# A change to a kernel

A Trainium2 kernel in raw Bass for eight cores. Each change is traced through the code before it is run; then its result is given, and at the end why.

## The inputs

From the reference program:

~~~python
D_MODEL = 2048
BATCH = 16
SEQ = 256
DEPTH = 1
DEC_BATCH = 4
DEC_SEQ = 2048
PAST_LEN = 512
GRID_W = 64
N_HEADS_A = 16
HEAD_DIM_A = 64
WIDTH_A = N_HEADS_A * HEAD_DIM_A
NA_ROWS = 8
NA_COLS = 16
N_GROUPS_B = 8
GROUP_DIM_B = 128
WIDTH_B = N_GROUPS_B * GROUP_DIM_B
CHUNK = 128
MIX_WIDTH = WIDTH_A + WIDTH_B
IN_WIDTH = 3 * WIDTH_A + 2 * WIDTH_B
D_FF = 5632
N_MOD = 9
EPS = 1e-6
Q_BLOCK = 128
NEG_INF = -1e30
def setup_inputs(seed: int = 0) -> dict:
    key = jax.random.key(seed)
    ks = jax.random.split(key, 26)
    f32 = jnp.float32
    D, L = D_MODEL, DEPTH
    def nrm(k, shape, s):
        return jax.random.normal(k, shape, f32) * s
    def gain(k, shape):
        return 1.0 + 0.01 * jax.random.normal(k, shape, f32)
    return {
        "x_prompt": nrm(ks[0], (BATCH, SEQ, D), 1.0),
        "x_sample": nrm(ks[1], (DEC_BATCH, DEC_SEQ, D), 1.0),
        "cache_k": nrm(ks[2], (DEC_BATCH, L, PAST_LEN, N_HEADS_A, HEAD_DIM_A), 1.0),
        "cache_v": nrm(ks[3], (DEC_BATCH, L, PAST_LEN, N_HEADS_A, HEAD_DIM_A), 1.0),
        "c": nrm(ks[4], (DEC_BATCH, D), 1.0),
        "c_ctx": nrm(ks[5], (D,), 1.0),
        "w_ada": nrm(ks[6], (L, D, N_MOD * D), 0.1 * D ** -0.5),
        "b_ada": nrm(ks[7], (L, N_MOD * D), 0.01),
        "ffn1_norm": gain(ks[8], (L, D)),
        "ffn1_w_gate": nrm(ks[9], (L, D, D_FF), D ** -0.5),
        "ffn1_w_up": nrm(ks[10], (L, D, D_FF), D ** -0.5),
        "ffn1_w_down": nrm(ks[11], (L, D_FF, D), D_FF ** -0.5),
        "mix_norm": gain(ks[12], (L, D)),
        "w_in": nrm(ks[13], (L, D, IN_WIDTH), D ** -0.5),
        "rpb": nrm(ks[14], (L, N_HEADS_A, 2 * NA_ROWS - 1, 2 * NA_COLS - 1), 0.1),
        "gmlp_norm": gain(ks[15], (L, WIDTH_B)),
        "w_s": nrm(ks[16], (L, N_GROUPS_B, CHUNK, CHUNK), CHUNK ** -0.5),
        "b_s": gain(ks[17], (L, N_GROUPS_B, CHUNK)),
        "out_norm_a": gain(ks[18], (L, WIDTH_A)),
        "out_norm_b": gain(ks[19], (L, WIDTH_B)),
        "w_out": nrm(ks[20], (L, MIX_WIDTH, D), MIX_WIDTH ** -0.5),
        "ffn2_norm": gain(ks[21], (L, D)),
        "ffn2_w_gate": nrm(ks[22], (L, D, D_FF), D ** -0.5),
        "ffn2_w_up": nrm(ks[23], (L, D, D_FF), D ** -0.5),
        "ffn2_w_down": nrm(ks[24], (L, D_FF, D), D_FF ** -0.5),
        "final_norm": gain(ks[25], (D,)),
    }
~~~

## The kernel

This version passes the check below. Parts that the changes do not touch are left out, as marked.

~~~python
import contextlib
import numpy as np
import concourse.bass as bass
import concourse.mybir as mybir
from concourse.bass_utils import run_bass_kernel_spmd
F32 = mybir.dt.float32
BF16 = mybir.dt.bfloat16
AF = mybir.ActivationFunctionType
ALU = mybir.AluOpType
AX = mybir.AxisListType
D = 2048
DFF = 5632
NFG = 22
# ... lines 14 to 17 left out
X0, H0, G0, WD0, A0, G1, T0 = 4, 84, 124, 148, 164, 172, 196
WSLAB = [4, 5, 6, 7, 12, 13, 14, 15, 16, 17, 18, 19, 8, 9, 10, 11, 0, 1, 2, 3]
LOCAL = {0: [(0, 0, 5), (2, 0, 7), (4, 0, 7), (6, 0, 7), (8, 4, 7), (10, 6, 7)],
         1: [(4, 8, 9), (6, 8, 11), (8, 8, 13), (10, 8, 15), (12, 8, 15), (14, 10, 15), (16, 12, 15), (18, 14, 15)]}
# ... lines 22 to 27 stand in the diff
    def __init__(self, sem, step, at):
        self.sem = sem
        self.step = step
        self.value = 0
        self.at = at
    def up(self, key):
        self.value += self.step
        self.at[key] = self.value
        return self.sem, self.step
# ... lines 37 to 52 left out
    def wait_ge(self, sig, key):
        value = 1 if self.first else sig.at[key]
        if self.first or self.met.get(sig, 0) < value:
            self.met[sig] = value
            self.h.wait_ge(sig.sem, value)
class Group:
    pass
def weave(main, *sides):
    state = [[gen, start, start, every, 0] for gen, start, every in sides]
    m = 0
    for _ in main:
        for s in state:
            while s[0] is not None and s[1] <= m:
                if next(s[0], "end") == "end":
                    s[0] = None
                s[4] += 1
                s[1] = s[2] + s[4] * s[3]
        m += 1
    for s in state:
        if s[0] is not None:
            for _ in s[0]:
                pass
# ... lines 75 to 145 left out
        ev.st = ev.side = None
# ... lines 147 to 153 left out
        ev.bank = g.turn_bank % 8
# ... lines 155 to 219 left out
class Builder:
    def __init__(self, tables):
# ... lines 222 to 226 left out
        def din(name, shape):
            return dt(name, list(shape), F32, kind="ExternalInput").ap()
        def dout(name, shape):
            return dt(name, list(shape), F32, kind="ExternalOutput").ap()
        self.xp = din("xp", [512, D])
        self.xs = din("xs", [1280, D])
        self.ck = din("ck", [512, 1024])
        self.cv = din("cv", [512, 1024])
        self.cvec = din("cvec", [128, 32])
        self.w_ada = din("w_ada", [72, 128, 4096])
        self.b_ada = din("b_ada_fm", [128, 144])
        self.gains = din("gains", [128, 64])
        self.gains_mix = din("gains_mix", [128, 16])
        self.gnorm_bc = din("gnorm_bc", [128, 1024])
        self.bs_bc = din("bs_bc", [128, 1024])
        self.w_sT = din("w_sT", [128, 1024])
        self.bs_bc_s = din("bs_bc_s", [128, 1024])
        self.w_sT_s = din("w_sT_s", [128, 1024])
        self.w1g = din("w1g", [2 * NFG, 128, 2048])
        self.w1u = din("w1u", [2 * NFG, 128, 2048])
        self.w1d = din("w1d", [NFG, 128, 4096])
        self.w2g = din("w2g", [2 * NFG, 128, 2048])
        self.w2u = din("w2u", [2 * NFG, 128, 2048])
# ... lines 250 to 255 stand in the diff
        self.ys = dout("ys", [1024, D])
        self.sk = dout("sk", [512, 1024])
        self.sv = dout("sv", [512, 1024])
# ... lines 259 to 261 left out
    def f32(self, kb, n):
        off = int(kb * 256)
        assert off * 4 == kb * 1024 and off + n <= WORDS, (kb, n)
        return self.arena[:, off:off + n]
# ... lines 266 to 269 left out
    def bank(self, b, n=512):
        return self.ps[:, b * 512:b * 512 + n]
# ... lines 272 to 283 left out
    def layout(self):
        f32, b16 = self.f32, self.b16
        self.ident = f32(0, 128)
# ... lines 287 to 289 left out
        self.gains_t = f32(2.5, 64).rearrange("p (k c) -> p k c", k=4)
# ... lines 291 to 306 left out
        self.n1 = self.site("n1", None, [f32(T0, 512), f32(T0 + 2, 512), f32(T0 + 4, 256)],
                            [f32(T0 + 5, 512), f32(T0 + 7, 512)], D)
# ... lines 309 to 345 left out
        self.p1 = self.site("p1", None, [self.rstdP], [f32(A0, 512), f32(A0 + 2, 512)], D)
        self.p1.sets = (0, 0)
        self.F1P = self.ffn("f1p", 1, [self.tp1], G1, A0, (self.w1g, self.w1u, self.w1d), 1, "tanh", 1)
        self.p2 = self.site("p2", [b16(T0 + k, 512) for k in range(4)], [f32(T0 + 4, 512)],
                            [f32(A0, 512), f32(A0 + 2, 512)], D)
# ... lines 351 to 391 left out
        self.s3 = self.site("s3", [b16(T0 + k, 512) for k in range(4)], [f32(T0 + 4, 512), f32(T0 + 6, 512)],
                            [f32(116, 512), f32(118, 512)], D)
# ... lines 394 to 398 left out
        self.p3 = self.site("p3", [b16(T0 + k, 512) for k in range(4)], [f32(T0 + 8, 512)],
                            [f32(T0 + 4, 512), f32(T0 + 6, 512)], D)
        self.p3.sets = (3, 6)
        self.F2 = self.ffn("f2", 2, self.s2 + [self.tp2], G0, 116, (self.w2g, self.w2u, self.w2d), 4, "silu", 1)
# ... lines 403 to 409 stand in the diff
        F.name, F.which, F.tiles, F.weights, F.gk, F.mode, F.lead = name, which, tiles, weights, gk, mode, lead
        F.units = [(fg, t) for fg in range(NFG) for t in range(len(tiles))]
        F.wg = [self.b16(gkb + 4 * k, 2048).rearrange("p (c f) -> p c f", c=16) for k in range(3)]
# ... lines 413 to 443 left out
    def sp_program(self, e):
        S = self.S
        for name, dst, src in (
            ("c_ident", self.ident, self.identd),
            ("c_cvec", self.cvec_t, self.cvec),
            ("c_small", self.gains_t, self.gains.rearrange("p (k c) -> p k c", k=4)),
# ... lines 450 to 489 left out
        for ev in g.stores:
            e.wait_ge(S("mx_ev_" + ev.st), ("P", ev.i, "st"))
# ... lines 492 to 500 left out
        for k in range(8):
            e.h.dma_start(out=self.xS2[:, 2 * k:2 * k + 2, :], in_=self.xscr[:, 2 * k:2 * k + 2, :]).then_inc(*S("xs_in%d" % k, True).up("all"))
        e.wait_ge(S("n_hm"), ("mp", 1, 0, 7))
# ... lines 504 to 514 stand in the diff
        for k in (9, 10, 11):
            e.wait_ge(S("y_out%d" % (k % 3), True), k)
    def sp_eb(self, e, k):
        S = self.S
        hd, part = divmod(k, 2)
# ... lines 520 to 522 left out
    def sp_prompt_in(self, e):
        S = self.S
        e.wait_ge(S("n_h"), ("n1", "s2", 15))
        for k in range(9):
            if k < 8:
                ts, half = divmod(k, 2)
# ... lines 529 to 531 left out
            if k:
                ts, half = divmod(k - 1, 2)
# ... lines 534 to 537 left out
    def pool_program(self, e):
        S = self.S
# ... lines 540 to 551 left out
        weave(self.pool_ffn(e, F, self.GS), (self.pool_ada_side(e), 1, 5.5), (self.pool_ada_rest(e), 50, 16.5))
# ... lines 553 to 569 left out
        weave(self.pool_ffn(e, F, self.GP), (self.pool_prefetch(e), 300, 1))
# ... lines 571 to 576 left out
        F = self.F2
# ... lines 578 to 593 left out
        self.pool_wo(e, 15)
        e.wait_ge(S("mo_mm"), self.mo_key(15))
        self.pool_wd(e, F, 0, None)
# ... lines 597 to 602 stand in the diff
        done = {ev.si: ev.i for ev in g.plan if ev.last_of_slab and ev.si is not None}
        if g.isS:
            kb = [ev.i for ev in g.plan if ev.kind == "kb"][-1]
# ... lines 606 to 608 left out
        S = self.S
# ... lines 610 to 616 left out
        S = self.S
# ... lines 618 to 621 left out
        S = self.S
# ... lines 623 to 628 left out
        S = self.S
# ... lines 630 to 638 left out
        S = self.S
# ... lines 640 to 646 left out
    def pool_gu(self, e, F, up, hc, after):
        S = self.S
        if after is not None:
# ... lines 650 to 653 left out
    def pool_wd(self, e, F, fg, after):
        S = self.S
        if after is not None:
            e.wait_ge(S("mx_mm"), after)
        e.h.dma_start(out=F.wd[fg % 2], in_=F.weights[2][fg].rearrange("p (fc d) -> p fc d", fc=2)).then_inc(
            *S("%s_wd%d" % (F.name, fg % 2), True).up(fg))
    def pool_ffn(self, e, F, nxt):
        S, f = self.S, F.name
        nt = len(F.tiles)
        for what, u, i in ffn_order(len(F.units), F.lead):
            if what == "mark":
                yield
                continue
            fg, t = F.units[u]
            if t != nt - 1:
                continue
            if what == "dn" and i == 15:
                e.wait_ge(S("fd_mm"), (f, u, 15))
                if fg + 2 < NFG:
                    self.pool_wd(e, F, fg + 2, None)
                elif nxt is not None:
                    self.pool_slab(e, nxt, fg + 2 - NFG + 3)
            elif what == "gu" and i % 16 == 15:
                for fc, up in ([(0, 0), (0, 1), (1, 0), (1, 1)] if u == 0 else [(i // 32, i // 16 % 2)]):
                    if u == 0 and i < 63:
                        continue
                    hc = 2 * fg + fc
                    if hc + 3 < 2 * NFG:
                        e.wait_ge(S("fu_mm" if up else "fg_mm"), (f, u, fc))
                        self.pool_gu(e, F, up, hc + 3, None)
    def pe_program(self, e):
        S = self.S
# ... lines 686 to 694 left out
        weave(self.pe_ffn(e, self.F1S), (self.pe_ada_side(e), 1, 5.5), (self.pe_ada_rest(e), 50, 16.5), (self.pe_prompt_in(e), 60, 35))
        e.wait_ge(S("fd_acc"), ("f1s", len(self.F1S.units) - 1, 15))
# ... lines 697 to 701 left out
        weave(self.pe_ffn(e, self.F1P), (self.pe_attn_s(e), 0, 1.6))
        e.wait_ge(S("fd_acc"), ("f1p", len(self.F1P.units) - 1, 15))
# ... lines 704 to 708 left out
        weave(self.pe_mixout(e, "S", self.s2, self.ms, 0, self.s3, (2, 3)), (self.pe_attn_p(e), 0, 2.5))
        run(self.pe_mixout(e, "P", [self.tp2], self.mp, 8, self.p3, (5,)))
        e.wait_ge(S("mo_acc"), ("P", 15, 0))
        for t in ("s0", "s1"):
            e.wait_ge(S("n_rstd"), ("s3", t))
        N = len(self.F2.units)
        weave(self.pe_ffn(e, self.F2), (self.pe_out(e, 0), 16 * (N - 1) + 5, 0.6), (self.pe_out(e, 1), 16 * N + 6, 0.7))
        run(self.pe_out(e, 2))
    def pe_x_in(self, e, ts):
        S = self.S
        e.wait_ge(S("x_in%d" % (ts % 3), True), ts)
        for q in range(4):
            k = 4 * ts + q
            if k >= 6:
                e.wait_ge(S("x_ev_act" if q % 2 == 0 else "x_ev_dve"), divmod(k - 6, 4))
            for r in range(4):
                dc = 4 * q + r
                mm = e.h.transpose(self.bank(XBANKS[k % 6])[:, r * 128:(r + 1) * 128], self.stage[ts % 3][:, dc * 128:(dc + 1) * 128], self.ident)
            mm.then_inc(*S("x_tr").up((ts, q)))
    def pe_norm1(self, e, t):
        S = self.S
# ... lines 730 to 733 left out
        for gr in range(4):
            e.wait_ge(S("n_sq"), ("n1", t, gr))
            for r in range(4):
                mm = e.h.matmul(self.bank(7, n), lhsT=self.onesb, rhs=self.sq4[gr % 2][:, r, 0:n],
                                start=gr == 0 and r == 0, stop=gr == 3 and r == 3)
            mm.then_inc(*S("n_sum").up(("n1", t, gr)))
    def pe_ada(self, e, a):
        S = self.S
# ... lines 742 to 746 left out
        for cc in range(2):
            j = 2 * ADA[a] + cc
            for dc in range(16):
                mm = e.h.matmul(self.bank(4)[:, 2 * j:2 * j + 2], lhsT=self.ada_slabs[a % 3][:, dc, cc * 128:(cc + 1) * 128],
                                rhs=self.scT[:, 2 * dc:2 * dc + 2], start=dc == 0, stop=dc == 15)
        mm.then_inc(*S("ada_mm").up(a))
# ... lines 753 to 760 left out
    def pe_prompt_in(self, e):
        S = self.S
        for k in range(9):
# ... lines 764 to 771 left out
            for c in range(8):
                mm = e.h.transpose(self.bank(5 + c // 4)[:, (c % 4) * 128:(c % 4 + 1) * 128], self.pstage[:, c * 128:(c + 1) * 128], self.ident)
            mm.then_inc(*S("pp_tr").up(k))
# ... lines 775 to 778 left out
    def pe_prompt_sum(self, e, k, part):
        S = self.S
# ... lines 781 to 784 left out
        for c in range(4):
            mm = e.h.matmul(self.bank(7)[:, ts * 128:(ts + 1) * 128], lhsT=self.onesb, rhs=self.psq[:, c, :],
                            start=half == 0 and part == 0 and c == 0, stop=half == 1 and part == 1 and c == 3)
        mm.then_inc(*S("pp_sum").up((k, part)))
    def pe_stat(self, e, z, t, dc, n, bank, first, stop):
        S = self.S
# ... lines 791 to 793 left out
        e.h.matmul(self.bank(bank, n), lhsT=self.onesb, rhs=z.sq[k % 4][:, 0:n], start=first, stop=stop).then_inc(
            *S("n_sum").up((z.name, t, dc)))
    def pe_stat_out(self, e, z, t, dc):
        S = self.S
# ... lines 798 to 800 left out
        for st in range(4):
            mm = e.h.matmul(self.bank(4 + t % 2)[:, 4 * t + st:4 * t + st + 1], lhsT=z.sq[k % 4][:, st * 128:(st + 1) * 128],
                            rhs=self.onesb[:, 0:1], start=dc == 0 and st == 0, stop=dc == 15 and st == 3, skip_group_check=True)
        mm.then_inc(*S("n_sum").up((z.name, t, dc)))
    def pe_ffn(self, e, F):
        S, f = self.S, F.name
        units = F.units
        downs, late = [], []
        for what, u, i in ffn_order(len(units), F.lead):
# ... lines 810 to 812 left out
            fg, t = units[u]
            T = F.tiles[t]
            n = T.n
            if what == "gu":
# ... lines 817 to 835 left out
                mm = e.h.matmul(self.bank(bank, n), lhsT=slab[:, dc, :], rhs=T.h(dc), start=dc == 0, stop=dc == 15)
                if dc == 15:
                    mm.then_inc(*S("fu_mm" if up else "fg_mm").up((f, u, fc)))
                continue
            k = len(downs)
            if i == 0:
                e.wait_ge(S("%s_wd%d" % (f, fg % 2), True), fg)
# ... lines 843 to 845 left out
            for fc in range(2):
                mm = e.h.matmul(self.bank(2 + k % 2, n), lhsT=F.wd[fg % 2][:, fc, i * 128:(i + 1) * 128],
                                rhs=F.actb[u % 3][:, fc, 0:n], start=fc == 0, stop=fc == 1)
            downs.append((f, u, i))
            mm.then_inc(*S("fd_mm").up((f, u, i)))
# ... lines 851 to 856 left out
    def pe_ffn_stat(self, e, F, t, dc):
        S = self.S
        T = F.tiles[t]
# ... lines 860 to 870 left out
    def pe_mixin(self, e, g):
        S, nm = self.S, g.name
        for ev in g.plan:
            if ev.kind == "kb":
                T = ev.tile
                for dc in range(16):
                    e.wait_ge(S("n_h"), (g.n.name, T.name, dc))
                    for b in range(8):
# ... lines 879 to 883 left out
                        mm = e.h.matmul(self.bank(b, T.n), lhsT=g.slots[si][:, dc, (b % 2) * 128:(b % 2 + 1) * 128], rhs=T.h(dc),
                                        start=dc == 0, stop=dc == 15)
                mm.then_inc(*S("mx_mm").up((nm, ev.i)))
# ... lines 887 to 889 left out
            if ev.kind == "ck":
                e.wait_ge(S("ck_in%d" % (ev.ts % 2), True), ev.ts)
                for r in range(4):
                    c = 4 * ev.cc + r
                    mm = e.h.transpose(self.bank(ev.bank)[:, r * 128:(r + 1) * 128], self.cst[ev.ts % 2][:, c * 128:(c + 1) * 128], self.ident)
                mm.then_inc(*S("mx_mm").up((nm, ev.i)))
                continue
            if ev.kind == "gm":
# ... lines 898 to 900 left out
                for k in range(4):
                    mm = e.h.matmul(self.bank(ev.bank)[:, k * 128:(k + 1) * 128],
                                    lhsT=g.vn[s % 2][:, 4 * ev.half + k, ev.gg * 128:(ev.gg + 1) * 128],
                                    rhs=g.wsT[:, 2 * s + ev.gg, :], start=True, stop=True)
                mm.then_inc(*S("gm_mm").up((nm, s, ev.gg, ev.half)))
# ... lines 906 to 908 left out
            for dc in range(16):
                if ev.kind in ("u", "q"):
                    mm = e.h.matmul(self.bank(ev.bank, ev.tile.n), lhsT=slab[:, dc, ev.cc * 128:(ev.cc + 1) * 128], rhs=ev.tile.h(dc),
                                    start=dc == 0, stop=dc == 15)
                else:
                    mm = e.h.matmul(self.bank(ev.bank, 256), lhsT=g.hsub(dc, ev.ts), rhs=slab[:, dc, :], start=dc == 0, stop=dc == 15)
            mm.then_inc(*S("mx_mm").up((nm, ev.i)))
    def pe_mixin_end(self, e, g):
        S, nm = self.S, g.name
        for ev in g.plan[-8:]:
            e.wait_ge(S("mx_ev_" + ev.side), (nm, ev.i, "cp"))
    def pe_attn_s(self, e):
        S, g = self.S, self.GS
        e.wait_ge(S("cv_in", True), "all")
        for c in range(NS + LAG + 4):
            if c < NS:
# ... lines 925 to 927 left out
                for hd in range(2):
# ... lines 929 to 933 left out
                    mm = e.h.matmul(self.bank(4 + hd, s.n), lhsT=lhsT, rhs=g.qT[o:o + 64, s.w, s.q0:s.q0 + s.n], start=True, stop=True)
                mm.then_inc(*S("sa_qk").up(c))
            y = c - LAG
            if 0 <= y < NS:
# ... lines 938 to 942 left out
                for b in (6, 7):
                    for hd in range(2):
                        o = 64 * hd
                        lhsT = self.onesb[:, 0:64] if b == 7 else values[:, s.w * 128 + o:s.w * 128 + o + 64]
                        mm = e.h.matmul(self.bank(b)[o:o + 64, s.o0:s.o0 + s.n], lhsT=lhsT, rhs=self.PT[y % 4][:, hd, 0:s.n],
                                        start=s.begins, stop=s.ends)
                mm.then_inc(*S("sa_pv").up(y))
            yield
        yield from self.pe_half_norm(e, self.ms, 2, (4, 5))
    def pe_half_norm(self, e, z, ntiles, banks):
        S = self.S
        prior = None
        for gi in range(2 * ntiles + 1):
            for k in range(8):
                if prior is not None:
                    pg, pk, b = prior
                    half, t = divmod(pg, ntiles)
                    if pk == 0 and pg >= len(banks):
                        e.wait_ge(S("n_rstd"), (z.name,) + divmod(pg - len(banks), ntiles))
# ... lines 962 to 968 left out
    def pe_attn_p(self, e):
        S, g = self.S, self.GP
        for c in range(18):
            if c < 16:
                seq, w = divmod(c, 8)
                if c:
                    e.wait_ge(S("pa_exp"), c - 1)
                for hd in range(2):
                    o = 64 * hd
                    for kc in range(2):
                        mm = e.h.matmul(self.bank(4 + hd)[:, kc * 256:(kc + 1) * 256],
                                        lhsT=g.kT[o:o + 64, w, (2 * seq + kc) * 128:(2 * seq + kc + 1) * 128],
                                        rhs=g.qT[o:o + 64, w, seq * 256:(seq + 1) * 256], start=True, stop=True)
                mm.then_inc(*S("pa_qk").up(c))
            y = c - 1
            if 0 <= y < 16:
                seq, w = divmod(y, 8)
# ... lines 986 to 988 left out
                for oc in (0, 256):
                    for kc in range(2):
                        for hd in range(2):
                            o = 64 * hd
                            lhsT = self.onesb[:, 0:64] if oc else g.v[:, 2 * seq + kc, w * 128 + o:w * 128 + o + 64]
                            mm = e.h.matmul(self.bank(6 + y % 2)[o:o + 64, oc:oc + 256], lhsT=lhsT,
                                            rhs=self.PP[y % 4][:, hd, kc * 256:(kc + 1) * 256], start=kc == 0, stop=kc == 1)
                mm.then_inc(*S("pa_pv").up(y))
            yield
        yield from self.pe_half_norm(e, self.mp, 1, (4, 5))
    def pe_mixout(self, e, nm, tiles, zin, j0, z, banks):
        S = self.S
# ... lines 1001 to 1004 left out
        for d in range(16):
            j = j0 + d // 2
            e.wait_ge(S("sl_in%d" % self.wo_slot(j), True), ("o", j))
            for t, T in enumerate(tiles):
                if cnt >= 2:
                    e.wait_ge(S("mo_acc"), keys[cnt - 2])
                for mc in range(16):
# ... lines 1012 to 1014 left out
                    mm = e.h.matmul(self.bank(cnt % 2, T.n), lhsT=self.wo[self.wo_slot(j)][:, mc, d % 2 * 128:(d % 2 + 1) * 128],
                                    rhs=zin.parts[half][:, mc % 8, T.tok:T.tok + T.n], start=mc == 0, stop=mc == 15)
                    if mc == 15:
                        mm.then_inc(*S("mo_mm").up((nm, d, t)))
# ... lines 1019 to 1025 left out
                    self.pe_stat(e, z, T1.name, d1, T1.n, banks[t1], d1 == 0, d1 == 15)
                yield
        for T1, t1, d1 in late:
            self.pe_stat(e, z, T1.name, d1, T1.n, banks[t1], d1 == 0, d1 == 15)
# ... lines 1030 to 1049 stand in the diff
        S = self.S
        e.wait_ge(S("c_cvec", True), "all")
        e.h.activation(self.scT, self.cvec_t, AF.Silu).then_inc(*S("sc_t").up("all"))
        e.wait_ge(S("c_eps"), "all")
# ... lines 1054 to 1061 left out
        weave(self.act_ffn(e, self.F1S), (self.act_apply(e, self.n1, self.sh[1:]), 0, 0.75), (self.act_prompt_in(e), 60, 35))
# ... lines 1063 to 1065 left out
        weave(self.act_ffn(e, self.F1P), (self.act_apply(e, self.p1, [self.tp1]), -1, 0.5), (self.act_attn_s(e), 0, 1.6))
        self.act_mixin(e, self.GP)
        weave(self.act_mixout(e, "S", self.s2, self.s3), (self.act_attn_p(e), 0, 2.5))
        weave(self.act_mixout(e, "P", [self.tp2], self.p3), (self.act_apply(e, self.s3, self.s2), 0, 1.9))
        N = len(self.F2.units)
        weave(self.act_ffn(e, self.F2), (self.act_apply(e, self.p3, [self.tp2]), 0, 1.5),
              (self.act_out(e, 0), 16 * (N - 1) + 5, 0.6), (self.act_out(e, 1), 16 * N + 6, 0.7))
        run(self.act_out(e, 2))
    def act_norm1(self, e, t, ts):
        S = self.S
        n = self.sh[t].n
        e.wait_ge(S("x_ev_act"), (ts, 2))
        e.wait_ge(S("x_ev_dve"), (ts, 3))
# ... lines 1079 to 1086 left out
        self.act_rstd(e, self.n1.rstd[t][:, 0:n], self.bank(7, n), D, ("n1", "s%d" % t))
    def act_rstd(self, e, out, sums, Dn, key):
        S = self.S
# ... lines 1090 to 1093 left out
        S = self.S
        for T in tiles:
# ... lines 1096 to 1101 left out
        S = self.S
# ... lines 1103 to 1107 left out
    def act_prompt_in(self, e):
        S = self.S
# ... lines 1110 to 1124 left out
        self.act_rstd(e, self.rstdP, self.bank(7), D, ("p1", "p"))
    def act_ffn(self, e, F):
        S, f = self.S, F.name
        units = F.units
        prior = None
        for what, u, i in ffn_order(len(units), F.lead):
            if what == "mark":
                yield
                continue
            fg, t = units[u]
            T = F.tiles[t]
# ... lines 1136 to 1157 left out
        S = self.S
        T, z = F.tiles[t], F.fin
# ... lines 1160 to 1172 left out
    def act_mixin(self, e, g):
        S, nm = self.S, g.name
# ... lines 1175 to 1177 left out
        for ev in g.plan:
# ... lines 1179 to 1192 left out
            elif ev.kind == "vg":
# ... lines 1194 to 1200 left out
                if n >= 2:
                    e.wait_ge(S("gv_sum"), (nm,) + divmod(n - 2, g.nts))
# ... lines 1203 to 1212 left out
            if ev.st == "act":
# ... lines 1214 to 1216 left out
                e.h.copy(g.ost[ev.ob], self.bank(ev.bank, 256)).then_inc(*S("mx_ev_act").up((nm, ev.i, "st")))
    def act_eb(self, e, k0, k1):
        S = self.S
# ... lines 1220 to 1230 left out
    def act_attn_s(self, e):
        S = self.S
        two = self.ps[:, 4 * 512:6 * 512].rearrange("p (b x) -> p b x", b=2)
        mixed = None
        for c in range(NS + LAG + 4):
# ... lines 1236 to 1245 left out
            if 0 <= y < NS and STEPS[y].ends:
                e.wait_ge(S("sa_cp"), y)
                if mixed is not None:
# ... lines 1249 to 1256 left out
    def act_half_norm(self, e, z, tiles):
        S = self.S
        nt = len(tiles)
        for gi in range(2 * nt + 1):
            half, t = divmod(gi, nt)
            for k in range(8):
                if gi and k == 2:
                    ph, pt = divmod(gi - 1, nt)
                    e.wait_ge(S("n_sum"), (z.name, ph, pt, 7))
                    if gi >= 3:
                        e.wait_ge(S("n_hm"), (z.name,) + divmod(gi - 3, nt) + (7,))
                    self.act_rstd(e, z.rstd[(gi - 1) % 2], self.bank(4 + (gi - 1) % 2), 1024, (z.name, ph, pt))
                if gi < 2 * nt:
                    if half == 1 and z is self.ms:
# ... lines 1271 to 1275 left out
        S = self.S
# ... lines 1277 to 1296 left out
    def act_mixout(self, e, nm, tiles, z):
        S = self.S
# ... lines 1299 to 1303 left out
                self.act_square(e, z, (z.name, T.name, d), T.x(d), T.n)
                yield
        for t, T in enumerate(tiles):
            e.wait_ge(S("n_sum"), (z.name, T.name, 15))
# ... lines 1308 to 1318 stand in the diff
                    e.h.activation(o[:, q * 512:(q + 1) * 512], self.bank(YBANKS[16 * t + 4 * st + q]), AF.Identity,
                                   scale=self.rstd4[t][:, st:st + 1]).then_inc(*S("y_ev_act").up((t, st, q)))
                yield
    def out_place(self, e, t, st):
        S = self.S
        k = 4 * t + st
        e.wait_ge(S("n_rstd"), ("fin", t))
        e.wait_ge(S("fu_mm"), ("f2", len(self.F2.units) - 2, 1))
        if k >= 3:
            e.wait_ge(S("y_out%d" % (k % 3), True), k - 3)
    def dve_program(self, e):
        S = self.S
# ... lines 1331 to 1339 left out
        for s in range(2):
            e.wait_ge(S("mod_ev"), (0, s))
            e.h.scalar_tensor_tensor(self.coef[:, s, 0, :], self.mod(s, 1), 1.0, self.gains_t[:, 0, :], ALU.add, ALU.mult).then_inc(
# ... lines 1343 to 1346 left out
        weave(self.dve_ffn(e, self.F1S), (self.dve_apply(e, self.n1, self.sh[1:]), 0, 0.75), (self.dve_ada_side(e), 1, 5.5),
              (self.dve_ada_rest(e), 50, 16.5), (self.dve_prompt_in(e), 60, 35))
        self.dve_mixin(e, self.GS)
        weave(self.dve_ffn(e, self.F1P), (self.dve_apply(e, self.p1, [self.tp1]), -1, 0.5), (self.dve_attn_s(e), 0, 1.6))
        self.dve_mixin(e, self.GP)
        weave(self.dve_mixout(e, "S", self.s2), (self.dve_attn_p(e), 0, 2.5))
        weave(self.dve_mixout(e, "P", [self.tp2]), (self.dve_apply(e, self.s3, self.s2), 0, 1.9))
        N = len(self.F2.units)
        weave(self.dve_ffn(e, self.F2), (self.dve_apply(e, self.p3, [self.tp2]), 0, 1.5),
              (self.dve_out(e, 0), 16 * (N - 1) + 5, 0.6), (self.dve_out(e, 1), 16 * N + 6, 0.7))
        run(self.dve_out(e, 2))
    def dve_ada(self, e, j0, j1, after):
        S = self.S
        e.wait_ge(S("ada_mm"), after)
        psv = self.bank(4)[:, 0:288].rearrange("p (j s) -> p j s", s=2)
        for s in range(2):
            e.h.tensor_tensor(self.modT[:, s, j0:j1], psv[:, j0:j1, s], self.bada_t[:, j0:j1], ALU.add).then_inc(*S("mod_ev").up((j0, s)))
    def dve_ada_side(self, e):
        S = self.S
# ... lines 1366 to 1368 left out
        for s in range(2):
            e.wait_ge(S("mod_ev"), (32, s))
            e.h.tensor_scalar(self.coef[:, s, 1, :], self.mod(s, 2), 0.5, None, ALU.mult).then_inc(*S("coef").up(("g1", s)))
        e.wait_ge(S("coef"), ("g1", 1))
        yield
    def dve_ada_rest(self, e):
        S = self.S
# ... lines 1376 to 1378 left out
        for s in range(2):
            e.wait_ge(S("mod_ev"), (48, s))
            for kk, mi, gi in ((2, 4, 1), (3, 7, 2)):
                e.h.scalar_tensor_tensor(self.coef[:, s, kk, :], self.mod(s, mi), 1.0, self.gains_t[:, gi, :], ALU.add, ALU.mult)
            e.h.tensor_scalar(self.coef[:, s, 4, :], self.mod(s, 8), 0.5, None, ALU.mult).then_inc(*S("coef").up("rest" if s else "rest0"))
        e.wait_ge(S("coef"), "rest")
        yield
    def dve_apply(self, e, z, tiles):
        S = self.S
        for T in tiles:
            ti = int(T.name[1:] or 0) if T.name != "p" else 0
            e.wait_ge(S("n_rstd"), (z.name, T.name))
            for dc in range(16):
                if z is self.p1 and dc % 4 == 0:
# ... lines 1393 to 1397 left out
                e.h.scalar_tensor_tensor(z.ntmp[dc % 2][:, 0:T.n], T.x(dc), self.coef[:, T.s, z.sets[0], dc:dc + 1], z.rstd[ti][:, 0:T.n],
                                         ALU.mult, ALU.mult).then_inc(*S("n_tmp").up((z.name, T.name, dc)))
                yield
    def dve_prompt_in(self, e):
        S = self.S
# ... lines 1403 to 1411 left out
    def dve_ffn(self, e, F):
        S, f = self.S, F.name
        units = F.units
        nt = len(F.tiles)
        nd = 0
        for what, u, i in ffn_order(len(units), F.lead):
            if what == "mark":
                yield
                continue
            fg, t = units[u]
            T = F.tiles[t]
            n = T.n
            if what == "gu":
                if (u == 0 and i == 63) or (u > 0 and i % 32 == 31):
                    for fc in (range(2) if u == 0 else [i // 32]):
# ... lines 1427 to 1430 left out
                        if F.mode == "silu":
                            e.wait_ge(S("fu_mm"), (f, u, fc))
                            e.h.tensor_tensor(F.actb[u % 3][:, fc, 0:n], F.sg[:, 0:n], self.bank(ub, n), ALU.mult).then_inc(
                                *S("f_act").up((f, u, fc)))
                            continue
                        e.h.scalar_tensor_tensor(F.sg[:, 0:n], F.sg[:, 0:n], 1.0, self.bank(gb, n), ALU.add, ALU.mult).then_inc(
                            *S("f_s1").up((f, u, fc)))
                        e.wait_ge(S("fu_mm"), (f, u, fc))
                        e.wait_ge(S("f_s1"), (f, u, fc))
                        e.h.scalar_tensor_tensor(F.actb[u % 3][:, fc, 0:n], F.sg[:, 0:n], 0.5, self.bank(ub, n), ALU.mult, ALU.mult).then_inc(
# ... lines 1441 to 1445 left out
            e.h.scalar_tensor_tensor(T.x(i), self.bank(2 + nd % 2, n), self.coef[:, T.s, F.gk, i:i + 1], T.x(i), ALU.mult, ALU.add).then_inc(
                *S("fd_acc").up((f, u, i)))
            nd += 1
    def dve_mixin(self, e, g):
        S, nm = self.S, g.name
# ... lines 1451 to 1453 left out
        if not g.isS:
            e.wait_ge(S("fd_mm"), ("f1p", len(self.F1P.units) - 1, 15))
        for ev in g.plan:
# ... lines 1457 to 1476 left out
            elif ev.kind == "gm":
# ... lines 1478 to 1483 left out
                e.h.tensor_tensor(g.gtmp[k].rearrange("p (s i) -> p s i", s=4), self.bank(ev.bank).rearrange("p (s i) -> p s i", s=4),
                                  g.bs[:, gr * 128:(gr + 1) * 128].unsqueeze(1).broadcast_to([128, 4, 128]), ALU.add).then_inc(
# ... lines 1486 to 1488 left out
                e.h.tensor_tensor(g.gu[:, gr, c0:c0 + 512], g.gtmp[k], g.gu[:, gr, c0:c0 + 512], ALU.mult).then_inc(*S("gm_out").up(key))
# ... lines 1490 to 1493 left out
            if ev.st == "dve":
# ... lines 1495 to 1497 left out
                e.h.tensor_copy(g.ost[ev.ob], self.bank(ev.bank, 256)).then_inc(*S("mx_ev_dve").up((nm, ev.i, "st")))
    def dve_vn(self, e, g, s):
        S, nm = self.S, g.name
# ... lines 1501 to 1510 left out
    def dve_attn_s(self, e):
        S, g = self.S, self.GS
        mixed = None
        for c in range(NS + LAG + 4):
# ... lines 1515 to 1521 left out
            if c < NS and STEPS[c].kind == "loc":
# ... lines 1523 to 1525 left out
                for a, n, col in s.parts:
                    i = e.h.tensor_tensor(self.PT[c % 4][:, :, a:a + n], self.PT[c % 4][:, :, a:a + n],
                                          self.eb[s.w % 2][:, :, col:col + n], ALU.mult)
                i.then_inc(*S("sa_pt").up(c))
            y = c - LAG - 3
            if 0 <= y < NS and STEPS[y].ends:
# ... lines 1532 to 1534 left out
                e.h.tensor_tensor(g.qT[:, s.w, s.t * 512:(s.t + 1) * 512], self.ocp[0], self.rd, ALU.mult).then_inc(*S("sa_mix").up(y))
            yield
        yield from self.dve_half_norm(e, self.ms, [(0, 512), (512, 512)])
    def dve_half_norm(self, e, z, tiles):
        S = self.S
        nt = len(tiles)
        todo = {3: [0], 4: [1], 5: [2, 3], 6: [4, 5], 7: [6, 7]}
        for gi in range(2 * nt + 1):
            for m in range(8):
                if gi:
                    half, t = divmod(gi - 1, nt)
                    c0, n = tiles[t]
                    for k in todo.get(m, []):
                        e.wait_ge(S("n_rstd"), (z.name, half, t))
                        part = z.parts[half][:, k, c0:c0 + n]
                        e.h.scalar_tensor_tensor(part, part, self.gmix_t[:, 8 * half + k:8 * half + k + 1], z.rstd[(gi - 1) % 2],
                                                 ALU.mult, ALU.mult).then_inc(*S("n_hm").up((z.name, half, t, k)))
                yield
    def dve_attn_p(self, e):
        S, g = self.S, self.GP
        for c in range(18):
            y = c - 2
            if 0 <= y:
                seq, w = divmod(y, 8)
                e.wait_ge(S("pa_rd"), y)
                e.h.tensor_tensor(g.qT[:, w, seq * 256:(seq + 1) * 256], self.bank(6 + y % 2)[:, 0:256], self.prd[y % 2], ALU.mult).then_inc(
# ... lines 1561 to 1563 left out
    def dve_mixout(self, e, nm, tiles):
        S = self.S
        cnt = 0
        for d in range(16):
            for t, T in enumerate(tiles):
# ... lines 1569 to 1574 left out
                    e.wait_ge(S("xp_in%d" % (d // 4), True), "p2")
                e.h.scalar_tensor_tensor(T.x(d), self.bank(cnt % 2, T.n), self.mod(T.s, 5)[:, d:d + 1], T.x(d), ALU.mult, ALU.add).then_inc(
                    *S("mo_acc").up((nm, d, t)))
                cnt += 1
# ... lines 1579 to 1598 stand in the diff
def _slabs(w, n):
    k, m = w.shape
    return np.ascontiguousarray(np.asarray(w, np.float32).reshape(k // 128, 128, m // n, n).transpose(2, 1, 0, 3).reshape(m // n, 128, -1))
def _row_slabs(w):
    k, n = w.shape
    return np.ascontiguousarray(np.asarray(w, np.float32).reshape(k // 256, 2, 128, n).transpose(0, 2, 1, 3).reshape(k // 256, 128, 2 * n))
def _bias_table(rpb_l, par):
    kc = np.arange(64)[:, None]
    qc = np.arange(64)[None, :]
    dcidx = np.clip(kc - qc + 15, 0, 30)
    cs = np.clip(qc - 8, 0, 48)
    colvalid = (kc >= cs) & (kc < cs + 16)
    T = np.full((16, 2, 64, 20, 64), NEG, np.float32)
    low, high = (-3, 4) if par == 0 else (-4, 3)
    for i in range(20):
        x = i - 6 if i < 10 else i - 14
        for a in range(2):
            e = x - a
            if abs(e) <= 7 and (i < 10 or low <= e <= high):
                dr = -e if par == 0 else e
                vals = rpb_l[:, dr + 7][:, dcidx]
                T[:, a, :, i, :] = np.where(colvalid[None], vals, np.float32(NEG))
    return np.ascontiguousarray(T.reshape(16, 128, 1280))
# ... lines 1622 to 1628 left out
def make_in_maps(x_prompt, x_sample, cache_k, cache_v, c, c_ctx, w_ada, b_ada,
                 ffn1_norm, ffn1_w_gate, ffn1_w_up, ffn1_w_down,
                 mix_norm, w_in, rpb, gmlp_norm, w_s, b_s, out_norm_a, out_norm_b, w_out,
                 ffn2_norm, ffn2_w_gate, ffn2_w_up, ffn2_w_down, final_norm):
    shared = {
        "w_ada": _slabs(w_ada[0], 256),
        "b_ada_fm": _fm(b_ada[0], 144),
        "gains": np.ascontiguousarray(np.concatenate(
            [_fm(ffn1_norm[0], 16), _fm(mix_norm[0], 16), _fm(ffn2_norm[0], 16), _fm(final_norm, 16)], axis=1)),
        "gains_mix": np.ascontiguousarray(np.concatenate([_fm(out_norm_a[0], 8), _fm(out_norm_b[0], 8)], axis=1)),
        "gnorm_bc": np.ascontiguousarray(np.broadcast_to(np.asarray(gmlp_norm[0], np.float32)[None, :], (128, 1024))),
        "bs_bc": np.ascontiguousarray(np.broadcast_to(np.asarray(b_s[0], np.float32).reshape(1, 1024), (128, 1024))),
        "w_sT": np.ascontiguousarray(np.asarray(w_s[0], np.float32).transpose(2, 0, 1).reshape(128, 1024)),
# ... lines 1642 to 1647 stand in the diff
    tables = [_bias_table(rpb_l, par) for par in (0, 1)]
    in_maps = []
    for core in range(N_CORES):
        b, par = core // 2, core % 2
        xs_full = np.asarray(x_sample[b], np.float32).reshape(32, 64, D)
        if par == 1:
            xs_full = xs_full[::-1]
        xs = np.ascontiguousarray(xs_full[0:20].reshape(1280, D))
        cv2 = np.stack([_fm(c_ctx, 16), _fm(c[b], 16)], axis=2).reshape(128, 32)
        ws_l = np.asarray(w_s[0], np.float32)
        bs_l = np.asarray(b_s[0], np.float32)
        if par == 1:
            perm = np.concatenate([np.arange(64, 128), np.arange(0, 64)])
# ... lines 1661 to 1663 left out
        m.update({
            "w_sT_s": np.ascontiguousarray(ws_l.transpose(2, 0, 1).reshape(128, 1024)),
            "bs_bc_s": np.ascontiguousarray(np.broadcast_to(bs_l.reshape(1, 1024), (128, 1024))),
            "xp": np.ascontiguousarray(np.asarray(x_prompt[2 * core:2 * core + 2], np.float32).reshape(512, D)),
            "xs": xs,
            "ck": np.ascontiguousarray(np.asarray(cache_k[b, 0], np.float32).reshape(512, 1024)),
            "cv": np.ascontiguousarray(np.asarray(cache_v[b, 0], np.float32).reshape(512, 1024)),
            "cvec": np.ascontiguousarray(cv2),
# ... lines 1672 to 1675 left out
def kernel(**inputs):
# ... lines 1677 to 1679 left out
    y_prompt = np.zeros((16, 256, D), np.float32)
    y_sample = np.zeros((4, 2048, D), np.float32)
    state_k = np.zeros((16, 1, 256, 16, 64), np.float32)
    state_v = np.zeros((16, 1, 256, 16, 64), np.float32)
    for core in range(N_CORES):
        r = res.results[core]
        b, par = core // 2, core % 2
        y_prompt[2 * core:2 * core + 2] = r["yp"].reshape(2, 256, D)
        state_k[2 * core:2 * core + 2, 0] = r["sk"].reshape(2, 256, 16, 64)
        state_v[2 * core:2 * core + 2, 0] = r["sv"].reshape(2, 256, 16, 64)
        ys = r["ys"].reshape(16, 64, D)
        yv = y_sample[b].reshape(32, 64, D)
# ... lines 1692 to 1696 left out
~~~

## The check

Each version is built for the chip and then run in the instruction-level simulator with its race detector on. The run must end, and the outputs must be finite and agree with the reference within bounds. A version can fail by a data race, a semaphore race, a deadlock, NaN or inf, wrong values, a read of memory that it has not written, or a refusal by the build. The simulator fills memory that was never written with NaN and refuses most reads of bytes that still belong to an earlier tile.

## Change 1, to the kernel above

~~~diff
--- before.py
+++ after.py
@@ -22,6 +22,7 @@
 LAG = 2
 XBANKS = [0, 1, 2, 3, 5, 6]
 YBANKS = [6, 7] * 8 + [0, 1, 6, 7] * 8
+YSIDE = ["dve" if k % 2 or (k >= 32 and k % 8 == 6) else "act" for k in range(48)]
 YPREV = [max([j for j in range(k) if YBANKS[j] == YBANKS[k]], default=None) for k in range(48)]
 ADA = [x for k in range(8) for x in (8 + k, k)] + list(range(16, 72))
 class Sig:
@@ -250,6 +251,7 @@
         self.w2d = din("w2d", [NFG, 128, 4096])
         self.w_in = din("w_in", [20, 128, 4096])
         self.w_out = din("w_out", [8, 128, 4096])
+        self.fgain_bc = din("fgain_bc", [128, D])
         self.biasT = din("biasT", [16, 128, 1280])
         self.identd = din("ident", [128, 128])
         self.yp = dout("yp", [512, D])
@@ -403,7 +405,7 @@
         self.fin = self.site("fin", [b16(T0 + k, 512) for k in range(4)], None, None, D)
         self.F2.fin, self.F2.fin_banks, self.F2.sites = self.fin, (4, 4, 4), ("s3", "s3", "p3")
         self.rstd4 = [f32(T0 + 10 + 0.125 * k, 4) for k in range(3)]
-        self.diag = f32(4, 2048).rearrange("p (c f) -> p c f", c=16)
+        self.fgain = f32(4, 2048)
         self.ostage = [f32(12 + 8 * k, 2048) for k in range(3)]
     def ffn(self, name, which, tiles, gkb, akb, weights, gk, mode, lead):
         F = Group()
@@ -504,11 +506,13 @@
         for k in range(4):
             e.h.dma_start(out=self.xP2[k // 2][:, 4 * (k % 2):4 * (k % 2) + 4, :], in_=self.xpscr[:, 4 * k:4 * k + 4, :]).then_inc(
                 *S("xp_in%d" % k, True).up("p2"))
+        e.wait_ge(S("fu_mm"), ("f2", len(self.F2.units) - 3, 1))
+        e.h.dma_start(out=self.fgain, in_=self.fgain_bc).then_inc(*S("fg_in", True).up("all"))
         for t in range(3):
             dst = self.yp if t == 2 else self.ys
             for st in range(4):
                 k = 4 * t + st
-                e.wait_ge(S("y_ev_act"), (t, st, 2))
+                e.wait_ge(S("y_gain"), (t, st))
                 e.wait_ge(S("y_ev_dve"), (t, st, 3))
                 row = (0 if t == 2 else 512 * t) + 128 * st
                 e.h.dma_start(out=dst[row:row + 128, :], in_=self.ostage[k % 3]).then_inc(*S("y_out%d" % (k % 3), True).up(k))
@@ -597,6 +601,18 @@
         e.wait_ge(S("mo_mm"), self.mo_key(14))
         self.pool_wd(e, F, 1, None)
         run(self.pool_ffn(e, F, None))
+        for t in range(3):
+            self.pool_out(e, t)
+    def pool_out(self, e, t):
+        S = self.S
+        e.wait_ge(S("fg_in", True), "all")
+        for st in range(4):
+            o = self.ostage[(4 * t + st) % 3]
+            for q in range(4):
+                if YSIDE[16 * t + 4 * st + q] == "act":
+                    e.wait_ge(S("y_ev_act"), (t, st, q))
+                    i = e.h.tensor_tensor(o[:, q * 512:(q + 1) * 512], o[:, q * 512:(q + 1) * 512], self.fgain[:, q * 512:(q + 1) * 512], ALU.mult)
+            i.then_inc(*S("y_gain").up((t, st)))
     def mo_key(self, j):
         return ("S", 2 * j + 1, 1) if j < 8 else ("P", 2 * (j - 8) + 1, 0)
     def slab_done(self, g):
@@ -1030,20 +1046,15 @@
     def pe_out(self, e, t):
         S = self.S
         T = self.F2.tiles[t]
-        if t == 0:
-            yield
-        e.wait_ge(S("diag"), "all")
         e.wait_ge(S("fd_acc"), ("f2", len(self.F2.units) - 3 + t, 15))
         for st in range(4):
             for q in range(4):
                 k = 16 * t + 4 * st + q
                 if YPREV[k] is not None:
                     pt, pr = divmod(YPREV[k], 16)
-                    e.wait_ge(S("y_ev_act" if YPREV[k] % 2 == 0 else "y_ev_dve"), (pt,) + divmod(pr, 4))
+                    e.wait_ge(S("y_ev_" + YSIDE[YPREV[k]]), (pt,) + divmod(pr, 4))
                 for r in range(4):
-                    c = 4 * q + r
-                    mm = e.h.matmul(self.bank(YBANKS[k])[:, r * 128:(r + 1) * 128], lhsT=T.x(c)[:, st * 128:(st + 1) * 128],
-                                    rhs=self.diag[:, c, :], start=True, stop=True)
+                    mm = e.h.transpose(self.bank(YBANKS[k])[:, r * 128:(r + 1) * 128], T.x(4 * q + r)[:, st * 128:(st + 1) * 128], self.ident)
                 mm.then_inc(*S("y_mm").up((t, st, q)))
                 yield
     def act_program(self, e):
@@ -1308,11 +1319,9 @@
             self.act_rstd(e, z.rstd[t], self.bank((2 + t) if nm == "S" else 5, T.n), D, (z.name, T.name))
     def act_out(self, e, t):
         S = self.S
-        if t == 0:
-            yield
         for st in range(4):
             for q in range(4):
-                if q % 2 == 0:
+                if YSIDE[16 * t + 4 * st + q] == "act":
                     self.out_place(e, t, st)
                     e.wait_ge(S("y_mm"), (t, st, q))
                     o = self.ostage[(4 * t + st) % 3]
@@ -1579,20 +1588,16 @@
                 yield
     def dve_out(self, e, t):
         S = self.S
-        if t == 0:
-            e.wait_ge(S("fu_mm"), ("f2", len(self.F2.units) - 3, 1))
-            for c in range(16):
-                i = e.h.tensor_scalar(self.diag[:, c, :], self.ident, self.gains_t[:, 3, c:c + 1], None, ALU.mult)
-            i.then_inc(*S("diag").up("all"))
-            yield
         for st in range(4):
             for q in range(4):
-                if q % 2:
+                if YSIDE[16 * t + 4 * st + q] == "dve":
                     self.out_place(e, t, st)
+                    e.wait_ge(S("fg_in", True), "all")
                     e.wait_ge(S("y_mm"), (t, st, q))
                     o = self.ostage[(4 * t + st) % 3]
-                    e.h.tensor_scalar(o[:, q * 512:(q + 1) * 512], self.bank(YBANKS[16 * t + 4 * st + q]),
-                                      self.rstd4[t][:, st:st + 1], None, ALU.mult).then_inc(*S("y_ev_dve").up((t, st, q)))
+                    e.h.scalar_tensor_tensor(o[:, q * 512:(q + 1) * 512], self.bank(YBANKS[16 * t + 4 * st + q]),
+                                             self.rstd4[t][:, st:st + 1], self.fgain[:, q * 512:(q + 1) * 512],
+                                             ALU.mult, ALU.mult).then_inc(*S("y_ev_dve").up((t, st, q)))
                 yield
 def _fm(vec, nch):
     return np.ascontiguousarray(np.asarray(vec, np.float32).reshape(nch, 128).T)
@@ -1642,6 +1647,7 @@
         "w1g": _slabs(ffn1_w_gate[0], 128), "w1u": _slabs(ffn1_w_up[0], 128), "w1d": _row_slabs(ffn1_w_down[0]),
         "w2g": _slabs(ffn2_w_gate[0], 128), "w2u": _slabs(ffn2_w_up[0], 128), "w2d": _row_slabs(ffn2_w_down[0]),
         "w_in": _slabs(w_in[0], 256), "w_out": _slabs(w_out[0], 256),
+        "fgain_bc": np.ascontiguousarray(np.broadcast_to(np.asarray(final_norm, np.float32)[None, :], (128, D))),
         "ident": np.eye(128, dtype=np.float32),
     }
     rpb_l = np.asarray(rpb[0], np.float32)
~~~

### Trace

1. The diff, hunk by hunk.
   - `YSIDE`: a 48-entry table naming the evacuating engine of each output quarter.
   - `self.fgain_bc`: a DRAM input, [128, 2048] fp32.
   - `self.diag` is replaced by `self.fgain = f32(4, 2048)`, the same bytes, 4 to 12 KiB.
   - SP: a wait on `fu_mm` (f2, N-3, 1), a DMA with `fg_in`, and a store wait on `y_gain` instead of `y_ev_act`.
   - Pool: `pool_out` after `pool_ffn`, multiplying in place in `ostage` and incrementing `y_gain`.
   - PE: the first yield and the `diag` wait go, the bank wait goes by `YSIDE`, and transposes replace the matmuls.
   - ACT: the first yield goes and the side test uses `YSIDE`.
   - DVE: the diag block goes, and `scalar_tensor_tensor` with `fgain` replaces `tensor_scalar`.
   - Host: `fgain_bc` joins `shared`.

2. `YSIDE` by hand. For k below 32, q = 0 and 2 are "act", and q = 1 and 3 are "dve". For t = 2, k = 32 + 4*st + q, and k % 8 == 6 holds for k = 38 (st 1, q 2) and k = 46 (st 3, q 2). These move to DVE. Every st still has q = 0 on ACT, so `i` in `pool_out` is always bound in its own st, and q = 3 is always DVE's last quarter.

3. Banks. Does DVE's new use of bank 6 break the reuse wait? `YBANKS[38]` is entry (38-16) % 4 = 2 of [0,1,6,7], bank 6. Its previous user is k = 34, an ACT quarter, so PE waits `y_ev_act` (2,0,2). k = 42 has YPREV 38, and PE waits `y_ev_dve` (2,1,2), which DVE now increments. k = 46 follows 42, on ACT. At the change of pattern, k = 18 on bank 6 follows k = 14. `"y_ev_" + YSIDE[YPREV[k]]` agrees with the incrementing engine in each case. DVE and ACT each wait `y_mm` for their quarter, so one bank never has two users.

4. Arithmetic. The old product was x.T times diag(gain), then the row scale. The new one is `transpose(..., self.ident)`, giving tokens on partitions and channels on the free axis, then rstd and `fgain`. Channel 512q + 128r + j meets `fgain[:, q*512:(q+1)*512]` at r*128 + j, and `fgain_bc` repeats `final_norm` on every partition in natural order. ACT quarters get rstd from `scale=` and gain from Pool; DVE quarters get both in one instruction. No quarter is multiplied twice: Pool and DVE test complementary strings.

5. Legality. The transpose has fp32 input, fp32 identity and fp32 PSUM output, 128 by 128, as `pe_x_in` does. The DVE instruction has one PSUM tensor, one SBUF tensor and a [128,1] SBUF scalar, within the Trainium skill's limit of one PSUM tensor input. Pool touches only SBUF. `fgain` and `ostage` start on partition 0. `ident` at 0 to 0.5 KiB is outside both.

6. Can the `fgain` DMA overwrite bytes still in use? The old DVE diag write covered the same 8 KiB, behind the same `fu_mm` (f2, N-3, 1). The new DMA does not inherit DVE's program order, so the dependency must pass through PE. The `fu_mm` increment is on the final dc matmul of up, fc 1, of the last s0 unit. The Trainium skill's TensorE page says MATMULs start and complete in program order, so all s0 gate and up reads are over. The layout line giving h its address is left out; the matching address and wait point to h of s0. Writes of that h precede the PE reads through `n_h`. Nothing printed uses those bytes afterwards except `fgain` readers.

7. First reads of `fgain`. DVE waits `fg_in` before each instruction and Pool waits it on entering each t. The DMA is the only increment of `fg_in`, and the wait covers its full value. SP needs only PE progress to unit N-3 after its earlier loads, so no cycle runs back to the output stage.

8. `ostage` reuse. For k = 0, ACT writes q 0 and 2, Pool waits `y_ev_act` for each, multiplies, and increments `y_gain` on the last. Does that increment cover the earlier Pool instruction? The Trainium skill's GPSIMD page says an instruction completes when all eight cores are done and each core takes instructions in turn; the cores work on their own partitions, so the second completion implies the first. SP waits `y_gain` (t,st) and `y_ev_dve` (t,st,3), then stores. For k = 3, in the same slot, ACT and DVE wait `y_out0` for k = 0 in `out_place`. Pool's read for k = 3 follows ACT's new write. For k = 11 the same chain goes through k = 8.

9. DVE and Pool use disjoint columns of one slot and both only read `fgain`. In t = 2, st 1, DVE owns columns 512 to 2047 and Pool owns 0 to 511. Port sharing would cost them time at most.

10. Removed waits. PE's `diag` wait implied `fu_mm` N-3, which PE itself issued. PE still waits `fd_acc` (f2, N-3+t, 15) before reading `T.x`, so final residual values are read. Engines still wait `n_rstd` before the scale.

11. Removed yields: can the earlier start deadlock? With start 16(N-1)+5 and every 0.6, the first real ACT step for t = 0 was at the next mark, +6, and is now at +5. ACT waits `n_rstd` ("fin", 0) there, and ACT itself issues that. If `act_ffn` issued it only at +6, ACT would block on itself. For t = 1 the start is 16N+6 with no yield, the old effective offset, so no slack is proved by it. The rstd line and `ffn_order` are left out. The 4-buffer `sq` ring makes a long lag of the sums unlikely, but does not settle the position. PE's third quarter, the first waiting on ACT, falls at +7. DVE's first working quarter, q = 1, falls at +6, after its no-op q = 0.

12. Pool order: `pool_out` runs after all of `pool_ffn`, whose last waits concern slab refills, not outputs. PE's next output quarters wait `y_ev_act`, not `y_gain`, so Pool starting late delays only stores. ACT stalls at k = 3 until the store of k = 0, while PE may stall behind it. Could Pool then be waiting on PE? The last refills are hc = 43, waiting on hc 40, and `wd` 21, waiting on unit group 19. Both precede the output marks, so the chain resolves.

13. Weighing. Data ordering, bank reuse, layout and arithmetic close on printed lines. The riskiest new access is the DMA into `fgain`, closed by `fu_mm` (f2, N-3, 1). The open point is the one-mark-earlier ACT wait, whose deciding lines are left out and for which no printed line shows a fault. The forecast is a pass, with a deadlock as the remaining risk.

Verdict before the run: it passes the check (chance of passing: 77 in 100).

### Result

The version deadlocked.

~~~text
DeadlockException: Deadlock detected!
simulate(): machine quiescent with 5 timeline(s) still parked — deadlock:
  Core 0: ACT waits for an instruction of its own.
  Core 0: ACT is stuck at I-31276 (EventSemaphore, just before kernel.py:1328): n_rstd (Sem115) is 25 and must be >= 26. ACT I-31282 (Activation, kernel.py:1103) would add 1, but comes 6 instructions after this wait, on the same engine; 2 more instructions would add to it.
  Core 0: SP is stuck at I-42435 (EventSemaphore, just before kernel.py:518): y_gain (Sem230) is 0 and must be >= 1. PL I-42150 (TensorTensor, kernel.py:614) would add 1, but comes 5 instructions after I-42145, where PL is stuck; 11 more instructions would add to it.
  Core 0: PL is stuck at I-42145 (EventSemaphore, just before kernel.py:614): fd_mm (Sem128) is 2439 and must be >= 2464. PE I-27645 (Matmult, kernel.py:863) would add 1, but comes 15 instructions after I-27630, where PE is stuck; 24 more instructions would add to it.
  Core 0: PE is stuck at I-27630 (EventSemaphore, just before kernel.py:1057): y_ev_act (Sem185) is 0 and must be >= 1. ACT I-31279 (Activation, kernel.py:1328) would add 1, but comes 3 instructions after I-31276, where ACT is stuck; 21 more instructions would add to it.
  Core 0: DVE is stuck at I-41092 (EventSemaphore, just before kernel.py:1598): n_rstd (Sem115) is 25 and must be >= 26. ACT I-31282 (Activation, kernel.py:1103) would add 1, but comes 6 instructions after I-31276, where ACT is stuck; 2 more instructions would add to it.
~~~

## Trying a fix

Step 11 found it: at 1328 ACT needs `n_rstd` 26 (it is 25), which its own I-31282 adds 6 instructions later. PE (`y_ev_act`), DVE, Pool and SP park behind it. Restoring the `t == 0` yield in all three output generators mends DVE's matching early wait and keeps their spacing.

~~~diff
--- before.py
+++ after.py
@@ -1046,4 +1046,6 @@
     def pe_out(self, e, t):
         S = self.S
+        if t == 0:
+            yield
         T = self.F2.tiles[t]
         e.wait_ge(S("fd_acc"), ("f2", len(self.F2.units) - 3 + t, 15))
@@ -1320,4 +1322,6 @@
     def act_out(self, e, t):
         S = self.S
+        if t == 0:
+            yield
         for st in range(4):
             for q in range(4):
@@ -1589,4 +1593,6 @@
     def dve_out(self, e, t):
         S = self.S
+        if t == 0:
+            yield
         for st in range(4):
             for q in range(4):
~~~

The yields move the first real steps of `t == 0` back to mark +6 on ACT and PE, and DVE's first `n_rstd` wait to +7, where the passing version had them. ACT's rstd then precedes its wait. The `fgain` load, Pool's in-place products and the new `YSIDE` split stay. The run never reached those stores, so a race or a wrong count there could still show, but the printed waits appear to close them. Chance of passing: 88 in 100.

The patched version deadlocked.

~~~text
DeadlockException: Deadlock detected!
simulate(): machine quiescent with 5 timeline(s) still parked — deadlock:
  Core 0: SP waits for PL, PL waits for PE, PE waits for ACT, ACT waits for SP.
  Core 0: SP is stuck at I-42435 (EventSemaphore, just before kernel.py:518): y_gain (Sem230) is 0 and must be >= 1. PL I-42150 (TensorTensor, kernel.py:614) would add 1, but comes 5 instructions after I-42145, where PL is stuck; 11 more instructions would add to it.
  Core 0: PL is stuck at I-42145 (EventSemaphore, just before kernel.py:614): fd_mm (Sem128) is 2447 and must be >= 2464. PE I-27793 (Matmult, kernel.py:863) would add 1, but comes 9 instructions after I-27784, where PE is stuck; 16 more instructions would add to it.
[cut]
~~~

### A second try, on top of the first

The first fault is gone: no engine waits for itself, and another that it hid shows. The message is cut after Pool's line. SP needs `y_gain` 1 from Pool. Pool needs `fd_mm` 2464, which is 22 × 7 × 16: the last down product of all, in `pool_ffn` under `dn`, 15. PE has reached 2447. ACT waits for SP, likely at quarter (0, 3, 0), whose `out_place` needs `y_out0` for k = 0; PE waits for ACT, so the cycle closes. Change 1 made stores wait for `pool_out`, which follows that wait. With `nxt` None and `fg + 2 >= NFG` it guards no refill. A repair can let Pool reach `pool_out` earlier. Waiting only when a refill follows does so and leaves every refill guarded.

~~~diff
--- before.py
+++ after.py
@@ -685,5 +685,6 @@
                 continue
             if what == "dn" and i == 15:
-                e.wait_ge(S("fd_mm"), (f, u, 15))
+                if fg + 2 < NFG or nxt is not None:
+                    e.wait_ge(S("fd_mm"), (f, u, 15))
                 if fg + 2 < NFG:
                     self.pool_wd(e, F, fg + 2, None)
~~~

In F2 Pool's last waits become the `fu_mm` wait of hc 40 in unit 62 and the `fd_mm` wait of unit 59, both before the output marks. Pool can then finish k = 0, SP stores it, and ACT passes `y_out0`. F1 keeps its waits, since `nxt` is set there. The dropped waits guarded no write. What remains is a fault in the stores or Pool's products, which no run has reached yet; that weighs less than the closed cycle. Chance of passing: 88 in 100.

The patched version passed the check.

The runs confirm both cures together in the simulator; this version was not run on a chip. Neither the PE and DVE yields nor the Pool guard were tested alone. "DVE's matching early wait" is unproven: the message shows DVE waiting on ACT's count. Of "before the output marks", the exact place rests on the left-out `ffn_order`. That ACT's wait for SP stood at quarter (0, 3, 0) is inferred from `out_place`, since the message is cut. The patch gives up the one-mark-earlier start for t = 0.

## Why change 1 failed

An in-order engine cannot pass a wait for its own later increment. The Trainium skill calls ACT's queue strict FIFO, so a chip would hang too. Before the change the `yield` that `weave` consumed first kept ACT's rstd ahead.

The second rule: work appended to a queue inherits every wait before it. Stores used to wait for ACT and DVE alone, so Pool's idle last wait held nobody.

The trace in hindsight. Step 11 put the right question, "If `act_ffn` issued it only at +6, ACT would block on itself", and left it open. The removed `yield` served t = 0 only; in ACT it set every step of t = 0 one place later, the first wait from +5 to +6, which was a printed hint that the position mattered. The exact place of the final rstd is not printed.

Step 12 is false on printed code. It listed Pool's last waits as refills only, but `e.wait_ge(S("fd_mm"), (f, u, 15))` stands before both tests and runs for the last two fg with `nxt` None. It also said a late Pool "delays only stores", which its own next sentences contradict: `out_place` waits `y_out` for k >= 3, so stores feed back to ACT and through `y_ev_act` to PE. "The chain resolves" rested on that incomplete list of waits. Step 13 carried the error on when it named the earlier ACT wait as the open point, and its claim that data ordering closes "on printed lines" overlooks that step 6 needed a left-out layout line.

The first message already left PE 25 downs to issue, 16 of them the last unit's, while Pool waited for all of them. The first try's forecast still said "the printed waits appear to close them". The unguarded wait and the feedback through `y_out` were both printed, and with that count they made a deadlock the likelier forecast; the exact place of the last downs among the output quarters rests on the left-out `ffn_order`. The second run showed the cycle.

To carry over. When a leading `yield` is removed from a woven side, recompute its first mark and check that no wait there needs a later main step of the same engine, directly or through another engine. When a stage is appended to a queue whose output feeds back to the others, list every wait ahead of it, including those that guard no load.
